# A change to a kernel

A Trainium2 kernel in raw Bass. Each change is traced through the code before it is run; then its result is given, and at the end why.

## The inputs

From the reference program:

~~~python
D_MODEL = 1024
BATCH = 1
SEQ = 512
DEPTH = 2
NORM_EPS = 1e-6
D_FF = 2816
FFN_RES_SCALE = 0.5
A_HEADS = 8
A_HEAD_DIM = 64
A_PATTERNS = ((128, 1), (512, 4), (2048, 16))
A_BLOCK = 128
B_HEADS = 4
B_HEAD_DIM = 128
B_CONV = 4
B_CHUNK = 64
C_D_INNER = 2 * D_MODEL
C_HEAD_DIM = 64
C_HEADS = C_D_INNER // C_HEAD_DIM
C_GROUPS = 4
C_STATE = 128
C_CONV = 4
C_CHUNK = 64
A_WIDTH = A_HEADS * A_HEAD_DIM
B_WIDTH = B_HEADS * B_HEAD_DIM
EVEN_IN = 3 * A_WIDTH + 4 * B_WIDTH + 2 * B_HEADS
C_XBC = C_D_INNER + 2 * C_GROUPS * C_STATE
ODD_IN = C_D_INNER + C_XBC + C_HEADS
N_EVEN = (DEPTH + 1) // 2
N_ODD = DEPTH // 2
HEAD_DIM = 64
FOX_HEADS = 6
DIFF_HEADS = 4
DIFF_QK_DIM = 32
DIFF_V_DIM = 64
DSA_HEADS = 6
DSA_KV_DIM = 64
IDX_HEADS = 4
IDX_DIM = 64
DSA_TOPK = 256
ROPE_THETA = 500000.0
ROPE_FRACTION = 4
Q_BLOCK = 128
FFN_HIDDEN = -(-8 * D_MODEL // (3 * 256)) * 256
MIX_WIDTH = FOX_HEADS * HEAD_DIM + DIFF_HEADS * DIFF_V_DIM + DSA_HEADS * HEAD_DIM
def setup_inputs(seed=0):
    out = dict(first_inputs(seed))
    for name, value in second_inputs(seed + 1).items():
        if name != "x":
            out[name + "_2"] = value
    return out
def setup_inputs(seed=0):
    import zlib
    import numpy as np
    out = dict(_drawn_inputs(seed))
    spreads = {}
    factors = {'odd_conv_b': 3.718,
     'attn_norm_2': 8.0,
     'fox_qn_2': 8.0,
     'fox_kn_2': 8.0,
     'diff_qn_2': 8.0,
     'diff_kn_2': 8.0,
     'diff_lq1_2': 4.202,
     'diff_lk1_2': 4.935,
     'diff_lq2_2': 8.0,
     'diff_lk2_2': 8.0,
     'diff_subln_2': 8.0,
     'dsa_qn_2': 8.0,
     'dsa_kn_2': 8.0,
     'ffn_norm_2': 8.0}
    for name, (base, spread) in spreads.items():
        noise = np.random.default_rng([zlib.crc32(name.encode()), seed]).standard_normal(out[name].shape)
        drawn = base * np.exp(spread * noise) if base else spread * noise
        out[name] = jnp.asarray(drawn.astype(out[name].dtype))
    for name, factor in factors.items():
        out[name] = (out[name] * factor).astype(out[name].dtype)
    return out
~~~

## The kernel

This version passes the check below. Parts that the changes do not touch are left out, as marked.

~~~python
import numpy as np
from contextlib import ExitStack
import concourse.bass as bass
from concourse import mybir
from concourse.alu_op_type import AluOpType as ALU
ACT = mybir.ActivationFunctionType
F32 = mybir.dt.float32
F32R = mybir.dt.float32r
AX = mybir.AxisListType.X
P = 128
S = 512
D = 1024
FF = 2816
NJ = FF // P
# ... lines 15 to 31 stand in the diff
class Idle:
    def step(self, *args, **kw):
        return self
    matmul = transpose = activation = copy = mul = tensor_tensor = tensor_scalar = tensor_copy = step
    scalar_tensor_tensor = reciprocal = tensor_reduce = tensor_tensor_reduce = step
    max = match_replace = dma_start = then_inc = step
class Engine:
# ... lines 39 to 42 left out
    def wait_ge(self, *step):
        if self.sems is None:
            return
        name, value = self.book[step]
        if value > self.seen.get(name, 0):
            self.seen[name] = value
            self.e.wait_ge(self.sems[name], value)
    def up(self, *step, also=(), by=1):
        name = step[0]
        self.count[name] = self.count.get(name, 0) + by
        for s in (step, *also):
            assert self.sems or s not in self.book, s
            self.book[s] = (name, self.count[name])
        return (self.sems[name] if self.sems else None), by
# ... lines 57 to 60 left out
    def advance(self, k=1):
        for _ in range(k):
            for line in list(self.beside):
                g, name, pace, _ = line
# ... lines 65 to 75 left out
class Ring:
    def __init__(self, items):
        self.items, self.n = list(items), 0
    def next(self):
        self.n += 1
        return self.items[(self.n - 1) % len(self.items)]
# ... lines 82 to 88 stand in the diff
        for name, n in plan:
            place[name] = at
            assert n % 8 == 0
# ... lines 92 to 97 stand in the diff
        self.banks = [ctx.enter_context(nc.psum_tensor(f"ps{i}", [P, 512], F32)) for i in range(8)]
# ... lines 99 to 110 stand in the diff
        self.tiles, self.first = [], {}
        self.kinds = stage_table(a)
        for n, st in enumerate(self.kinds):
            self.first[n] = len(self.tiles)
            self.tiles += st["tiles"]
        self.even, self.odd = Even(self), Odd(self)
        self.mix = {6: Mix(self, 0), 8: Mix(self, 1)}
    def cp(self, c, n=1):
        return self.CPt[:, c:c + n]
    def rp(self, c, n):
        return self.RPt[:, c:c + n]
    def kc(self, c, n=128):
        return self.KCt[:, c:c + n]
    def sm(self, n):
        o = self.small
        self.small += n
        assert self.small <= 1600
        return self.SMt[:, o:o + n]
    def halves(self, off, nf):
        return [self.ARr[:, off + y * nf * S:off + (y + 1) * nf * S].rearrange("p (f s) -> p f s", s=S) for y in range(2)]
    def take(self, use, b, freed):
        old, self.freed[b], self.bank[use] = self.freed.get(b), freed, b
        return b, old
    def ps(self, *use):
# ... lines 135 to 146 stand in the diff
def held_groups(nk, n, hold=1):
    kg = 2 if n > 256 else 4 if n > 128 else 8
    groups = list(range(0, nk, kg))
# ... lines 150 to 156 left out
def stage_table(a):
    def out(w, nk):
        return by_rows(w, nk, 0, 512) + by_rows(w, nk, 512, 512)
    def ffn(wg, wu, wd, row, factor):
# ... lines 161 to 163 left out
        return dict(kind="ffn", nk=NJ, row=row, factor=factor, tiles=tiles + out(wd, NJ))
    nw, st = a["norm_w"], []
    for l in range(2):
        f1, f2 = (ffn(*(a[n][l, x] for n in ("ffn_w_gate", "ffn_w_up", "ffn_w_down")), nw[l, 4 * x + 1:4 * x + 2], 0.5)
# ... lines 168 to 172 left out
            mid = dict(kind="even", nk=8, row=nw[0, 3:4], factor=1.0, tiles=tiles)
# ... lines 174 to 178 left out
            mid = dict(kind="odd", nk=16, row=nw[1, 3:4], factor=1.0, tiles=tiles + out(a["odd_w_out"][0], 16))
        st += [f1, mid, f2]
    for l in range(2):
        w, tiles = a["w_in_2"][l], []
        for c0, n in PIECES:
            tiles += by_rows(w, 8, c0, n)
        st.append(dict(kind="mix", nk=8, row=None, factor=None, tiles=tiles + out(a["w_out_2"][l], 8)))
        gu = a["w_gate_up_2"][l]
        st.append(ffn(gu[:, 0:FF], gu[:, FF:2 * FF], a["w_down_2"][l], None, None))
    return st
def split_hi(q, M, upto):
# ... lines 190 to 198 stand in the diff
        t = q.split
        q.split += 1
        h, l = M.split_of(t)
        q.wait_ge("w_hi", t)
        q.e.tensor_tensor(l, M.raw_of(t), h.bitcast(F32), ALU.subtract).then_inc(*q.up("w_lo", t))
def feed_act(q, M, y=0, steps=1):
    q.advance()
    split_hi(q, M, q.tile + 1 + AHEAD - y)
    q.tile += 1
    q.advance(steps - 1)
def feed_dve(q, M, y=0, steps=1):
    q.advance()
    split_lo(q, M, q.tile + 1 + AHEAD - y)
    q.tile += 1
    q.advance(steps - 1)
def feed_rows(feed, q, M, nk, n, hold=1, fine=False):
    kg, order = held_groups(nk, n, hold)
    for held in order:
        for y in range(len(held)):
            feed(q, M, y, 2 * kg if fine else 1)
def pe_cols(q, M, n, tag, f0, x, nk, ready, ring, freed, after=None):
    bs = [M.take(("acc", n, tag, f0 + j), ring.next(), freed(f0 + j)) for j in range(2)]
    for k0 in range(0, nk, 4):
# ... lines 222 to 224 left out
        wh, wl = M.weights(t)
        for j in range(2):
            b, old = bs[j]
            bank, f = M.banks[b][:, :], f0 + j
# ... lines 229 to 243 left out
def pe_rows(q, M, n, tag, x, nk, w, ready, ring, freed, hold=1, fine=False):
    bs = [M.take(("acc", n, tag, m), ring.next(), freed(m)) for m in range(4)]
    kg, order = held_groups(nk, w, hold)
    for held in order:
        ts = []
        for _ in held:
            if not fine:
                q.advance()
            ts.append(q.tile)
            q.tile += 1
        ks = [(k0 + y, y, t) for k0, t in zip(held, ts) for y in range(kg)]
        ends = held[-1] + kg == nk
        turns = [(m, z) for m in range(4) for z in ks] if ends else [(m, z) for z in ks for m in range(4)]
        for i, (m, (k, y, t)) in enumerate(turns):
            b, old = bs[m]
            if fine and i % 2 == 0:
                q.advance()
            bank, ms = M.banks[b][:, 0:w], slice(m * P, (m + 1) * P)
            wh, wl = M.weights(t)
            q.wait_ge("w_lo", t)
            q.wait_ge(*ready(k))
            if k == 0 and old:
                q.wait_ge(*old)
            q.e.matmul(bank, x[0][:, k, ms], wh[:, y, :], start=(k == 0), stop=False)
            q.e.matmul(bank, x[0][:, k, ms], wl[:, y, :], start=False, stop=False)
            mm = q.e.matmul(bank, x[1][:, k, ms], wh[:, y, :], start=False, stop=(k == nk - 1))
            used = (("w_used", t),) if m == 3 and y == kg - 1 else ()
            if k == nk - 1:
                mm.then_inc(*q.up("acc", n, tag, m, also=used))
            elif used:
                mm.then_inc(*q.up("acc", n, tag, m, "used", t, also=used))
def pe_turn(q, M, n, tag, src, ready, order, freed):
    bs = [M.take((tag, n, f), b, freed(f)) for f, b in order]
    for m in range(4):
        for (f, _), (b, old) in zip(order, bs):
            for step in ready(m):
                q.wait_ge(*step)
            if m == 0 and old:
                q.wait_ge(*old)
# ... lines 283 to 446 stand in the diff
        for _ in range(4):
            feed_act(q, M)
        for f in (j, j + 1):
            v = M.scr[5 + f % 4]
            q.wait_ge("acc", n, "g", f)
            if f >= 4:
                q.wait_ge("f_lo", n, f - 4)
            q.e.activation(v, M.ps("acc", n, "g", f)[:, :], ACT.Silu).then_inc(*q.up("f_silu", n, f))
            q.wait_ge("f_mul", n, f)
# ... lines 456 to 460 left out
        for _ in range(4):
# ... lines 462 to 466 left out
            q.e.tensor_tensor(v, M.ps("acc", n, "u", f)[:, :], v, ALU.mult).then_inc(*q.up("f_mul", n, f))
            q.wait_ge("f_hi", n, f)
            q.e.tensor_tensor(gl[:, f, :], v, gh[:, f, :].bitcast(F32), ALU.subtract).then_inc(*q.up("f_lo", n, f))
# ... lines 470 to 472 left out
    for step in ready:
# ... lines 474 to 506 left out
    for _ in range(4):
        yield
def conv_act(q, M, n, j, taps, bias):
    acc = M.scr[j % 4]
# ... lines 511 to 513 left out
    q.e.mul(acc, M.ps("acc", n, "c", j)[:, :], M.cp(taps + 4 * j + 3)).then_inc(*q.up("c_mul", n, j))
# ... lines 515 to 518 left out
    acc, x = M.scr[j % 4], M.ps("acc", n, "c", j)
# ... lines 520 to 528 left out
    freed = ("c_ev_d", n, j) if j % 2 else ("c_ev_a", n, j)
    b, old = M.take(("c_tp", n, j), ring.next(), freed)
# ... lines 531 to 534 left out
        mm = q.e.transpose(M.banks[b][:, c * P:(c + 1) * P], M.scr[j % 4][:, c * P:(c + 1) * P], M.IDN)
# ... lines 536 to 545 left out
    begun, at = [], 0
    while at < len(units) or any(y is not None for y in begun[-5:]):
        ready = at < len(units) and all(name in q.ended for name in units[at]["needs"])
# ... lines 549 to 555 left out
        b, old = M.take(("at_s", n, x), rs.next(), ("at_m", n, x))
        wide = max((u["i"] + 1) * P, 256)
        (qh, ql), (kh, kl) = u["q"], u["k"](wide)
        for step in u["ready"]:
# ... lines 560 to 685 left out
        A, R, X = M.AR, M.ARr, M.X
# ... lines 687 to 693 left out
        M.small = M.SM0
# ... lines 695 to 730 left out
        for step in (("c_ev_a", n, 6), ("c_ev_d", n, 7)) if c == 0 else (("nm_d", n, "r", c - 1),):
# ... lines 732 to 804 left out
    b, old = M.take(("gt_p", n), ring.next(), ("gt_a", n, "el"))
# ... lines 806 to 811 left out
def delta_pe(q, M, E, n, ring):
    e = q.e
    def bank(c, name, freed):
        b, old = M.take(("d_p", c, name), ring.next(), freed)
# ... lines 816 to 826 left out
    for c in range(4):
# ... lines 828 to 840 left out
        B = bank(c, "b1", ("d_v", c, "am"))
# ... lines 842 to 844 left out
        B = bank(c, "bd", ("d_a", c, "qdt"))
        q.wait_ge("d_v", c, "qd")
        turned(B, c, "bd", qq)
        B = bank(c, "b2", ("d_v", c, "qk"))
# ... lines 849 to 851 left out
        B = bank(c, "b3", ("d_a", c, "at"))
# ... lines 853 to 855 left out
        B = bank(c, "b4", ("d_a", c, "xx"))
        q.wait_ge("d_v", c, "x0")
        turned(B, c, "b4", E.Xi)
        for s in range(1, 7):
            yield
            B = bank(c, ("l1", s), ("d_a", c, "y", s))
# ... lines 862 to 875 left out
        B = bank(c, "bw", ("d_a", c, "wt"))
# ... lines 877 to 880 left out
        B = bank(c, "bv", ("d_v", c, "vn"))
# ... lines 882 to 891 left out
        if c < 3:
            B = bank(c, "bs", ("d_v", c, "st"))
            q.wait_ge("d_g", c, "kd")
            per_head(B, c, "bs", E.KD, E.VN)
        B = bank(c, "bo", ("d_a", c, "ob"))
# ... lines 897 to 916 left out
        e.activation(E.Dm, E.Dm, ACT.Exp, scale=-1.0).then_inc(*q.up("d_a", c, "em"))
# ... lines 918 to 999 left out
def delta_pool(q, M, E, n):
    e = q.e
    for c in range(4):
# ... lines 1003 to 1029 left out
        q.wait_ge("d_a", c, "at")
# ... lines 1031 to 1041 left out
def even_pe(q, M, n):
    E, x, xr = M.even, (M.XH, M.XL), x_ready(n)
    ring, side = Ring(range(6)), Ring((6, 7))
# ... lines 1045 to 1051 stand in the diff
    pe_rows(q, M, n, "z0", x, 8, 260, xr, ring, lambda m: ("z_a", n, 0, m))
    pe_rows(q, M, n, "z1", x, 8, 260, xr, ring, lambda m: ("gt_d", n, "gt", m))
    q.along(gates_pe(q, M, E, n, side))
# ... lines 1055 to 1061 left out
    for _ in at_pe(q, M, n, E.units(n), E.bufs, Ring((0, 1)), Ring((2,)), Ring((3,))):
        q.advance(2)
    q.finish()
    def src(m, f):
        return (E.OB if f > 3 else E.OA)[:, m, f % 4 * P:(f % 4 + 1) * P]
# ... lines 1067 to 1073 stand in the diff
    q.e.dma_start(E.KE, M.a["consts_e"]).then_inc(*q.up("econst", n, by=16))
    def evac(j):
# ... lines 1076 to 1085 left out
    for z, (c0, w) in enumerate(((0, 260), (260, 252))):
# ... lines 1087 to 1089 left out
            q.e.activation(E.ZB[:, m, c0:c0 + w], M.ps("acc", n, f"z{z}", m)[:, 0:w],
                           ACT.Silu).then_inc(*q.up("z_a", n, z, m))
    q.along(norms_act(q, E, n))
    q.along(gates_act(q, M, E, n))
    for tag, dst, scale in (("q", E.QA, 0.125), ("k", E.KA, 1.0)):
# ... lines 1095 to 1099 left out
                q.e.mul(dst[0][:, f, :], M.ps("acc", n, tag, f)[:, :], scale).then_inc(*q.up("qk_hi", n, tag, f))
# ... lines 1101 to 1103 left out
        q.e.copy(E.VA[:, m, :], M.ps("acc", n, "va", m)[:, :]).then_inc(*q.up("va_a", n, m))
    q.finish()
    q.along(delta_act(q, M, E, n))
    for _ in at_act(q, M, n, E.units(n), E.bufs):
# ... lines 1108 to 1139 left out
        q.e.tensor_copy(E.GT[:, m, :], M.ps("acc", n, "z1", m)[:, 252:260]).then_inc(*q.up("gt_d", n, "gt", m))
    q.along(norms_dve(q, E, n))
    q.along(gates_dve(q, M, E, n))
    for tag, dst, scale in (("q", E.QA, 0.125), ("k", E.KA, 1.0)):
# ... lines 1144 to 1148 left out
                q.e.scalar_tensor_tensor(dst[1][:, f, :], M.ps("acc", n, tag, f)[:, :], scale,
                                         dst[0][:, f, :].bitcast(F32), ALU.mult,
                                         ALU.subtract).then_inc(*q.up("qk_lo", n, tag, f))
# ... lines 1152 to 1154 left out
        q.e.tensor_copy(E.VA[:, m, :], M.ps("acc", n, "va", m)[:, :]).then_inc(*q.up("va_d", n, m))
# ... lines 1156 to 1160 left out
    for _ in at_dve(q, M, n, E.units(n), E.bufs):
# ... lines 1162 to 1182 left out
    for _ in delta_pool(q, M, E, n):
# ... lines 1184 to 1191 left out
        A, X = M.AR, M.X
# ... lines 1193 to 1195 left out
        M.small = M.SM0
# ... lines 1197 to 1204 left out
        self.junk = [piece(13), piece(14)]
# ... lines 1206 to 1242 left out
    b, old = M.take(("dc_p", n), ring.next(), ("dc_a", n, "et"))
# ... lines 1244 to 1251 left out
    e, ring = q.e, Ring(range(8))
# ... lines 1253 to 1384 left out
def ssd_pool(q, M, O, n):
# ... lines 1386 to 1391 left out
    for x in range(17):
        if x < 16:
            c, g = SSD[x]
            xd, xe, xs = O.xd[x % 3], O.xe[x % 3], O.XS[:, c, g * 512:(g + 1) * 512]
# ... lines 1396 to 1400 left out
        if x:
            x1 = x - 1
            c, g = SSD[x1]
            xs, y = O.XS[:, c, g * 512:(g + 1) * 512], O.y[x1 % 3]
# ... lines 1405 to 1411 left out
            e.tensor_tensor(y, y, xs, ALU.add).then_inc(*q.up("s_g", x1, "y"))
# ... lines 1413 to 1416 left out
def odd_pe(q, M, n):
    O, x, xr = M.odd, (M.XH, M.XL), x_ready(n)
    ring, side = Ring(range(6)), Ring((6, 7))
# ... lines 1420 to 1426 stand in the diff
    q.along(decay_pe(q, M, O, n, side))
    for z in range(1, 4):
        pe_rows(q, M, n, f"z{z}", x, 8, 512, xr, ring, lambda m: ("z_a", n, z, m))
    q.finish()
    ssd_pe(q, M, O, n)
# ... lines 1432 to 1438 stand in the diff
        if 2 <= j < 22:
            dst = O.XS if j < 18 else O.BK
# ... lines 1441 to 1455 left out
            q.e.activation(O.Z[:, m, z * 512:(z + 1) * 512], M.ps("acc", n, f"z{z}", m)[:, :],
                           ACT.Silu).then_inc(*q.up("z_a", n, z, m))
# ... lines 1458 to 1467 left out
def odd_dve(q, M, n):
    O = M.odd
    def evac(j):
        if 2 <= j < 22:
            dst = O.XS if j < 18 else O.BK
# ... lines 1473 to 1485 left out
                q.e.tensor_tensor(O.D3[:, m, :], M.ps("acc", n, "dt", m)[:, 0:32], M.rp(R_ODT, 32),
                                  ALU.add).then_inc(*q.up("dt", n, m))
# ... lines 1488 to 1506 left out
def odd_pool(q, M, n):
    O = M.odd
    for j in range(16, 24):
        dst = O.BT[:, j - 16, :] if j < 20 else O.CT[:, j - 20, :]
# ... lines 1511 to 1516 left out
FQ, FK, DQ, DK, IQ, IK, SQ, SK = 0, 3, 6, 8, 10, 12, 13, 16
# ... lines 1518 to 1530 left out
        A, R, X = M.AR, M.ARr, M.X
# ... lines 1532 to 1535 left out
        at = 4 * Q_N
# ... lines 1537 to 1548 left out
        M.small = M.SM0
# ... lines 1550 to 1552 left out
        for name, _, n, _ in self.scales:
# ... lines 1554 to 1630 left out
    for _ in range(steps):
# ... lines 1632 to 1671 left out
        freed = ("t_lo", n, f) if f < IQ or f > IK else ("t_ix_d" if f % 2 else "t_ix_a", n, f)
        b, old = M.take(("t_p", n, f), ring.next(), freed)
        for step in ready:
# ... lines 1675 to 1685 left out
    for f, _ in blocks:
# ... lines 1687 to 1698 left out
    for f, _ in blocks:
# ... lines 1700 to 1717 left out
        elif name in BEFORE:
# ... lines 1719 to 1769 left out
    for _ in range(6):
# ... lines 1771 to 1787 left out
    for _ in range(11 + MORE):
# ... lines 1789 to 1819 left out
    e.activation(X.c3, M.kc(K_CAUS, 512), ACT.Copy, scale=0.0).then_inc(*q.up("c_z", n, 0))
# ... lines 1821 to 1839 left out
    b, old = M.take(("c_p", n), ring.next(), ("c_rest", n))
# ... lines 1841 to 1869 left out
        W, acc = (i + 1) * P, X.sel[i]
# ... lines 1871 to 1905 left out
        W = (i + 1) * P
# ... lines 1907 to 1920 left out
        W = (i + 1) * P
# ... lines 1922 to 1946 left out
def subnorm_dve(q, X, n):
# ... lines 1948 to 1953 left out
    q.e.tensor_scalar(X.NO, X.NO, 1.0 / 64, EPS, ALU.mult, ALU.add).then_inc(*q.up("no", n, "eps"))
    yield
    yield
    q.wait_ge("no_a", n, "rt")
    q.e.reciprocal(X.NO, X.NO).then_inc(*q.up("no", n, "rec"))
# ... lines 1959 to 1966 left out
ENDS = {Q_IQ: ("index",), Q_DV: ("d",), Q_FV: ("gates",), Q_FQ: ("fq",), Q_FK: ("fk",), Q_SQ: ("s",)}
def mix_pe(q, M, n):
    X, xr = M.mix[n], x_ready(n)
# ... lines 1970 to 1976 stand in the diff
            q.along(g, name, n)
        if c0 == Q_DV:
            q.along(at_pe(q, M, n, X.units(M, n), X.bufs, rs, rt, ro), "attention", n, pace=0.5)
    rs.items, rt.items, ro.items = [4, 0, 1, 2], [5, 3], [6]
    q.ended.add(("product", n))
    q.finish("attention", n)
# ... lines 1983 to 1989 stand in the diff
    for c0, w in PIECES:
        feed_rows(feed_act, q, M, 8, w, fine=True)
        for m in range(4):
            q.wait_ge("acc", n, ("pj", c0), m)
            q.e.copy(X.PJ[:, m, c0:c0 + w], M.ps("acc", n, ("pj", c0), m)[:, 0:w]).then_inc(*q.up("pj", n, c0, m))
# ... lines 1995 to 2009 left out
def mix_dve(q, M, n):
    X = M.mix[n]
    for name, src, w, f in X.scales:
# ... lines 2013 to 2015 left out
    for c0, w in PIECES:
        feed_rows(feed_dve, q, M, 8, w, fine=True)
# ... lines 2018 to 2027 left out
    for f in range(8):
        q.wait_ge("o_hi", n, f)
        q.e.tensor_tensor(ol[:, f, :], M.ps("o_tp", n, f)[:, :], oh[:, f, :].bitcast(F32),
                          ALU.subtract).then_inc(*q.up("o_lo", n, f))
    out_dve(q, M, n)
def mix_pool(q, M, n):
    X = M.mix[n]
    def part(name):
        for _ in part_pool(q, M, X, n, name):
# ... lines 2037 to 2039 left out
    for c in range(4):
        v = X.OD[:, c, :].rearrange("p (h d) -> p h d", d=64)
        q.wait_ge("no", n, "o", c)
        q.e.tensor_tensor(v, v, M.rp(X.r0 + L_SUB, 64).unsqueeze(1).broadcast_to((P, 4, 64)),
# ... lines 2044 to 2050 stand in the diff
    q.wait_ge("in")
    join_act(q, M, -1)
    for n, st in enumerate(M.kinds):
# ... lines 2054 to 2063 left out
def sp(q, M):
    e, a = q.e, M.a
    e.dma_start(M.H, a["x"].rearrange("b (m p) d -> p (b m) d", p=P)).then_inc(*q.up("in", "x", by=16))
    e.dma_start(M.KCt[:, :], a["consts"]).then_inc(*q.up("in", "consts", by=16))
    e.dma_start(M.CPt[:, 0:C_N], a["colp"]).then_inc(*q.up("in", "colp", by=16))
    e.dma_start(M.RPt[:, 0:R_N], a["rowp"].partition_broadcast(P)).then_inc(*q.up("in", by=16))
    rows = {M.first[n] + (len(st["tiles"]) - 4 if st["kind"] == "even" else 8): n for n, st in enumerate(M.kinds)
            if st["row"] is not None}
    done = None
    for t, (src, nk, width) in enumerate(M.tiles):
# ... lines 2074 to 2088 stand in the diff
        e.dma_start(M.out[0, m * P:(m + 1) * P, :], M.H[:, m, :]).then_inc(*q.up("out", m, by=16))
    q.wait_ge("out", 3)
def build(nc, a, out):
    ctx = ExitStack()
    with ctx:
        M = Mem(nc, ctx, a, out)
# ... lines 2095 to 2101 left out
        M.freed, M.bank = {}, {}
        block = ctx.enter_context(nc.Block())
        @block.tensor
        def _(e):
            pe(Engine(e, book, sems), M)
        @block.scalar
        def _(e):
            act(Engine(e, book, sems), M)
        @block.vector
        def _(e):
            dve(Engine(e, book, sems), M)
        @block.gpsimd
        def _(e):
            pool(Engine(e, book, sems), M)
        @block.sync
        def _(e):
            sp(Engine(e, book, sems), M)
def constants():
# ... lines 2120 to 2122 left out
    c[:, K_TRI:K_TRI + P] = p[:, None] <= p[None, :]
    c[:, K_ONE:K_ONE + P] = 1
# ... lines 2125 to 2130 stand in the diff
    ce = np.zeros((P, E_N), np.float32)
    ce[:, E_M1:E_M1 + P] = level(1)
# ... lines 2133 to 2170 left out
def program(nc, arrays):
    a = {k: nc.dram_tensor("in_" + k, list(x.shape), F32, kind="ExternalInput").ap() for k, x in arrays.items()}
    out = nc.dram_tensor("out_y", [1, S, D], F32, kind="ExternalOutput").ap()
    build(nc, a, out)
# ... lines 2175 to 2181 stand in the diff
    return r.results[0]["out_y"]
~~~

## The check

Each version is built for the chip and then run in the instruction-level simulator with its race detector on. The run must end, and the outputs must be finite and agree with the reference within bounds. A version can fail by a data race, a semaphore race, a deadlock, NaN or inf, wrong values, a read of memory that it has not written, or a refusal by the build. The simulator fills memory that was never written with NaN and refuses most reads of bytes that still belong to an earlier tile.

## Change 1, to the kernel above

~~~diff
--- before.py
+++ after.py
@@ -15,17 +15,16 @@
 EPS = 1e-6
 BIG = 1e30
 LOW = -3e38
-RAW = 4
-SPL = 3
+SLOTS = 6
 SLOT = 1024
 AHEAD = 2
-HOLD = 2
+HOLD = 4
 C_PRE, C_ECONV, C_OCONV, C_OBIAS, C_ONORM, C_HNORM, C_N = 0, 80, 128, 224, 248, 264, 265
 R_EA, R_EDT, R_OA, R_ODT, R_DSK, R_L = 0, 4, 8, 40, 72, 104
 L_FB, L_FQ, L_FK, L_DQ, L_DK, L_SUB, L_SQ, L_SK, L_LQ1, L_LK1, L_LQ2, L_LK2, L_N = (
     0, 6, 70, 134, 166, 198, 262, 326, 390, 422, 454, 486, 518)
 R_N = R_L + 2 * L_N
-K_ID, K_TRI, K_ONE, K_LOW, K_CAUS, K_R64, K_R32, K_SEL, K_N = (0, 128, 256, 384, 512, 1024, 1088, 1120, 1128)
+K_ID, K_TRI, K_ONE, K_LOW, K_CAUS, K_R64, K_R32, K_SEL, K_EPS, K_N = (0, 128, 256, 384, 512, 1024, 1088, 1120, 1126, 1128)
 E_M1, E_LV, E_CM, E_N = 0, 128, 896, 1408
 Q_FQ, Q_FK, Q_FV, Q_FF, Q_DQ, Q_DK, Q_DV, Q_SQ, Q_SK, Q_SV, Q_IQ, Q_IK, Q_IW, Q_N = (
     0, 384, 768, 1152, 1158, 1414, 1670, 1926, 2310, 2374, 2438, 2694, 2758, 2762)
@@ -82,7 +81,7 @@
 class Mem:
     def __init__(self, nc, ctx, a, out):
         self.a, self.out = a, out
-        plan = (("H", 4 * D), ("X", 8192), ("W", RAW * SLOT), ("WS", SPL * 2 * SLOT), ("AR", 25088), ("CP", C_N + 7),
+        plan = (("H", 4 * D), ("X", 8192), ("WS", SLOTS * 2 * SLOT), ("AR", 25088), ("CP", C_N + 7),
                 ("RP", R_N + 4), ("KC", K_N), ("WR", D), ("SM", 1600))
         at, place, size = -(-nc.sbuf_base // 32) * 32, {}, dict(plan)
         ctx.enter_context(nc.sbuf_tensor("all", [P, sum(n for _, n in plan) + 8], F32))
@@ -92,6 +91,7 @@
             at += 4 * n
         def put(name, where, dt):
             return nc.alloc_sbuf_tensor_at(name, [P, size[where]], dt, offset=place[where])
+        size["W"], place["W"] = size["WS"], place["WS"]
         Ht, self.X, self.W, self.AR, self.CPt, self.RPt, self.KCt, self.WR, self.SMt = (
             put("f_" + n, n, F32) for n in ("H", "X", "W", "AR", "CP", "RP", "KC", "WR", "SM"))
         self.Xr, self.WS, self.ARr = (put("r_" + n, n, F32R) for n in ("X", "WS", "AR"))
@@ -99,12 +99,13 @@
         self.H = Ht[:, :].rearrange("p (m d) -> p m d", m=4)
         self.XH = self.Xr[:, 0:4096].rearrange("p (f s) -> p f s", s=S)
         self.XL = self.Xr[:, 4096:8192].rearrange("p (f s) -> p f s", s=S)
-        self.XN = self.AR[:, 0:4096].rearrange("p (m d) -> p m d", m=4)
+        self.XNs = {kind: self.AR[:, at:at + 4096].rearrange("p (m d) -> p m d", m=4) for kind, at in (
+            ("ffn", 11264), ("even", 10240), ("odd", 0), ("mix", 8192))}
         self.SC = self.AR[:, 20480:25088]
         self.scr = [self.SC[:, i * 512:(i + 1) * 512] for i in range(9)]
         self.IDN, self.TRI, self.ONE = self.kc(K_ID), self.kc(K_TRI), self.kc(K_ONE)
         self.small = 0
-        self.ss8, self.ss4, self.ss42, self.rst, self.wm = (self.sm(n) for n in (8, 4, 4, 8, 1))
+        self.ss0, self.ss1, self.rt, self.ss2, self.rst, self.wm = (self.sm(n) for n in (4, 4, 4, 4, 8, 1))
         self.st_nm, self.st_l, self.st_r = self.sm(24), self.sm(24), self.sm(24)
         self.SM0 = self.small
         self.freed, self.bank = {}, {}
@@ -135,12 +136,12 @@
         return self.banks[self.bank[use]]
     def raw_of(self, t):
         src, nk, width = self.tiles[t]
-        o = t % RAW * SLOT
+        o = t % SLOTS * 2 * SLOT
         return self.W[:, o:o + nk * width]
     def split_of(self, t):
         src, nk, width = self.tiles[t]
-        o = t % SPL * 2 * SLOT
-        return self.WS[:, o:o + nk * width], self.WS[:, o + SLOT:o + SLOT + nk * width]
+        o = t % SLOTS * 2 * SLOT
+        return self.WS[:, o + SLOT:o + SLOT + nk * width], self.WS[:, o:o + nk * width]
     def weights(self, t):
         width = self.tiles[t][2]
         return [x.rearrange("p (k n) -> p k n", n=width) for x in self.split_of(t)]
@@ -190,9 +191,7 @@
     while q.split < min(upto, len(M.tiles)):
         t = q.split
         q.split += 1
-        q.wait_ge(f"w_raw{t % RAW}", t)
-        if t >= SPL:
-            q.wait_ge("w_used", t - SPL)
+        q.wait_ge(f"w_raw{t % SLOTS}", t)
         q.e.copy(M.split_of(t)[0], M.raw_of(t)).then_inc(*q.up("w_hi", t))
 def split_lo(q, M, upto):
     while q.split < min(upto, len(M.tiles)):
@@ -283,164 +282,269 @@
             mm = q.e.transpose(M.banks[b][:, m * P:(m + 1) * P], src(m, f), M.IDN)
             if m == 3:
                 mm.then_inc(*q.up(tag, n, f))
-def tmps_of(M, n):
-    return M.scr if M.kinds[n]["kind"] == "even" else [M.X[:, i * 512:(i + 1) * 512] for i in range(6)]
-def act_square0(q, M, n):
-    if M.kinds[n]["row"] is None:
+def has_row(M, n):
+    return n >= 0 and M.kinds[n]["row"] is not None
+def junk_of(M, n):
+    kind = M.kinds[n]["kind"]
+    return [M.AR[:, 4096:4608], M.AR[:, 4608:5120]] if kind == "odd" else M.scr[5:7] if kind == "ffn" else M.scr[0:2]
+def xn_of(M, n):
+    return M.XNs["odd" if n < 0 else M.kinds[n]["kind"]]
+def half0_act(q, M, n):
+    if not has_row(M, n):
         return
-    tmps = tmps_of(M, n)
+    junk = junk_of(M, n)
     for m in range(4):
         q.wait_ge("acc", n, "o0", m)
         if m >= 2:
-            q.wait_ge("j_sq", n, m - 2, 0)
-        q.e.activation(tmps[m % 2], M.ps("acc", n, "o0", m)[:, :], ACT.Square,
-                       accum_out=M.ss8[:, 2 * m:2 * m + 1]).then_inc(*q.up("j_sq", n, m, 0))
+            q.wait_ge("j_sq0", n, m - 2)
+        q.e.activation(junk[m % 2], M.ps("acc", n, "o0", m)[:, :], ACT.Square,
+                       accum_out=M.ss0[:, m:m + 1]).then_inc(*q.up("j_sq0", n, m))
     q.e.activation(M.wm, M.rp(0, 1), ACT.Sqrt)
-def join_act(q, M, n):
-    row = n >= 0 and M.kinds[n]["row"] is not None
-    for x in range(10):
-        if n >= 0 and x in (2, 3):
-            split_hi(q, M, q.tile + x - 1)
+def half0_dve(q, M, n):
+    if has_row(M, n):
+        f2 = M.kinds[n]["factor"] ** 2
+        q.wait_ge("j_sq0", n, 3)
+        q.e.tensor_scalar(M.ss0, M.ss0, 1.0 / (D * f2), EPS / f2, ALU.mult, ALU.add).then_inc(*q.up("j_ms", n))
+    else:
         for m in range(4):
-            s = x - m
-            if s == 0 and row:
-                q.wait_ge("acc", n, "o1", m)
-                q.wait_ge("j_sq", n, (m - 2) % 4, 0 if m < 2 else 1)
-                q.e.activation(tmps_of(M, n)[m % 2], M.ps("acc", n, "o1", m)[:, :], ACT.Square,
-                               accum_out=M.ss8[:, 2 * m + 1:2 * m + 2]).then_inc(*q.up("j_sq", n, m, 1))
-            elif s == 1 and row:
-                q.wait_ge("j_ms", n, m, 0)
-                q.e.activation(M.ss4[:, m:m + 1], M.ss4[:, m:m + 1], ACT.Sqrt).then_inc(*q.up("j_rt", n, m, 0))
-            elif s == 3 and n < 9:
-                for step in (("in",), ("in",)) if n < 0 else (("j_h0", n, m), ("j_h1", n, m)):
-                    q.wait_ge(*step)
-                if n >= 0:
-                    q.wait_ge("acc", n, "o1", 3)
-                q.e.activation(M.XN[:, m, :], M.H[:, m, :], ACT.Square,
-                               accum_out=M.ss42[:, m:m + 1]).then_inc(*q.up("j_sq", n, m, 2))
-            elif s == 4 and n < 9:
-                q.wait_ge("j_ms", n, m, 1)
-                q.e.activation(M.ss42[:, m:m + 1], M.ss42[:, m:m + 1], ACT.Sqrt).then_inc(*q.up("j_rt", n, m, 1))
-            elif s == 5 and n < 9:
-                q.wait_ge("j_rs", n, m, 1)
-                q.e.mul(M.XN[:, m, 0:512], M.H[:, m, 0:512], M.rst[:, m:m + 1]).then_inc(*q.up("j_xa", n, m))
+            hv = M.H[:, m, 0:512]
+            q.wait_ge("acc", n, "o0", m)
+            q.e.tensor_tensor(hv, M.ps("acc", n, "o0", m)[:, :], hv, ALU.add).then_inc(*q.up("j_h0", n, m))
+def norm_act(q, M, n, m):
+    if not has_row(M, n):
+        return
+    f2 = M.kinds[n]["factor"] ** 2
+    q.wait_ge("acc", n, "o1", m)
+    q.e.activation(xn_of(M, n)[:, m, 0:512], M.ps("acc", n, "o1", m)[:, :], ACT.Square,
+                   accum_out=M.ss1[:, m:m + 1]).then_inc(*q.up("j_sq1", n, m))
+    q.wait_ge("j_ms", n)
+    q.wait_ge("j_sq1", n, m)
+    q.e.activation(M.rt[:, m:m + 1], M.ss1[:, m:m + 1], ACT.Sqrt, bias=M.ss0[:, m:m + 1],
+                   scale=1.0 / (D * f2)).then_inc(*q.up("j_rt1", n, m))
+def norm_dve(q, M, n, m):
+    if n < 0:
+        return
+    if not has_row(M, n):
+        hv = M.H[:, m, 512:D]
+        q.wait_ge("acc", n, "o1", m)
+        q.e.tensor_tensor(hv, M.ps("acc", n, "o1", m)[:, :], hv, ALU.add).then_inc(*q.up("j_h0", n, m, 1,
+                                                                                         also=(("j_h1", n, m),)))
+        return
+    xn = xn_of(M, n)
+    q.wait_ge("j_rt1", n, m)
+    q.e.reciprocal(M.rst[:, 4 + m:5 + m], M.rt[:, m:m + 1]).then_inc(*q.up("j_rs1", n, m))
+    q.wait_ge("j_rs1", n, m)
+    q.wait_ge("row", n)
+    for h in (1, 0):
+        hs = slice(h * 512, (h + 1) * 512)
+        q.e.scalar_tensor_tensor(xn[:, m, hs], M.ps("acc", n, f"o{h}", m)[:, :], M.rst[:, 4 + m:5 + m], M.WR[:, hs],
+                                 ALU.mult, ALU.mult).then_inc(*q.up("j_nb", n, m, h))
+    q.wait_ge("j_nb", n, m, 0)
+    q.e.tensor_tensor(M.H[:, m, 0:512], M.H[:, m, 0:512], xn[:, m, 0:512], ALU.add).then_inc(*q.up("j_h0", n, m))
+def join_pool(q, M, n):
+    if not has_row(M, n):
+        return
+    for m in range(4):
+        q.wait_ge("j_nb", n, m, 1)
+        q.e.tensor_tensor(M.H[:, m, 512:D], M.H[:, m, 512:D], xn_of(M, n)[:, m, 512:D],
+                          ALU.add).then_inc(*q.up("j_h1", n, m))
+def next_act(q, M, n, m):
     if n == 9:
         return
-    q.e.activation(M.wm, M.rp(0, 1), ACT.Silu)
-    for f in range(8):
-        if f == 0 and n >= 0:
-            q.wait_ge("j_h0", n, 3)
-            q.wait_ge("j_h1", n, 3)
-        q.wait_ge("j_tp", n, f)
-        q.e.mul(M.XH[:, f, :], M.ps("j_tp", n, f)[:, :], M.cp(C_PRE + (n + 1) * 8 + f)).then_inc(*q.up("j_xh", n, f))
-def join_dve(q, M, n):
-    row = n >= 0 and M.kinds[n]["row"] is not None
-    if row:
-        f2 = M.kinds[n]["factor"] ** 2
-        tmps = tmps_of(M, n)[2:]
-    for x in range(10):
-        if n >= 0 and x in (2, 3):
-            split_lo(q, M, q.tile + x - 1)
-        for m in range(4):
-            s = x - m
-            if s == 0 and row:
-                q.wait_ge("j_sq", n, m, 0)
-                q.wait_ge("j_sq", n, m, 1)
-                q.e.tensor_tensor(M.ss4[:, m:m + 1], M.ss8[:, 2 * m:2 * m + 1], M.ss8[:, 2 * m + 1:2 * m + 2],
-                                  ALU.add).then_inc(*q.up("j_ms", n, m, "sum"))
-                q.wait_ge("j_ms", n, m, "sum")
-                q.e.tensor_scalar(M.ss4[:, m:m + 1], M.ss4[:, m:m + 1], 1.0 / (D * f2), EPS / f2, ALU.mult,
-                                  ALU.add).then_inc(*q.up("j_ms", n, m, 0))
-            elif s == 1 and row:
-                q.wait_ge("j_rt", n, m, 0)
-                q.e.reciprocal(M.rst[:, 4 + m:5 + m], M.ss4[:, m:m + 1]).then_inc(*q.up("j_rs", n, m, 0))
-            elif s == 2 and row:
-                for h in range(2):
-                    i = (2 * m + h) % len(tmps)
-                    old = 2 * m + h - len(tmps)
-                    q.wait_ge("j_rs", n, m, 0)
-                    q.wait_ge("row", n)
-                    if old >= 0:
-                        q.wait_ge("j_h1" if old % 2 else "j_h0", n, old // 2)
-                    q.e.scalar_tensor_tensor(tmps[i], M.ps("acc", n, f"o{h}", m)[:, :], M.rst[:, 4 + m:5 + m],
-                                             M.WR[:, h * 512:(h + 1) * 512], ALU.mult,
-                                             ALU.mult).then_inc(*q.up("j_nb", n, m, h))
-                    if h == 0:
-                        q.wait_ge("j_nb", n, m, 0)
-                        q.e.tensor_tensor(M.H[:, m, 0:512], M.H[:, m, 0:512], tmps[i],
-                                          ALU.add).then_inc(*q.up("j_h0", n, m))
-            elif s == 2 and n >= 0:
-                for h in range(2):
-                    hv = M.H[:, m, h * 512:(h + 1) * 512]
-                    q.wait_ge("acc", n, f"o{h}", m)
-                    q.e.tensor_tensor(hv, M.ps("acc", n, f"o{h}", m)[:, :], hv,
-                                      ALU.add).then_inc(*q.up("j_h0", n, m, h, also=((f"j_h{h}", n, m),)))
-            elif s == 3 and n < 9:
-                q.wait_ge("j_sq", n, m, 2)
-                q.e.tensor_scalar(M.ss42[:, m:m + 1], M.ss42[:, m:m + 1], 1.0 / D, EPS, ALU.mult,
-                                  ALU.add).then_inc(*q.up("j_ms", n, m, 1))
-            elif s == 4 and n < 9:
-                q.wait_ge("j_rt", n, m, 1)
-                q.e.reciprocal(M.rst[:, m:m + 1], M.ss42[:, m:m + 1]).then_inc(*q.up("j_rs", n, m, 1))
-            elif s == 5 and n < 9:
-                q.wait_ge("j_rs", n, m, 1)
-                q.e.tensor_scalar(M.XN[:, m, 512:D], M.H[:, m, 512:D], M.rst[:, m:m + 1], None,
-                                  ALU.mult).then_inc(*q.up("j_xb", n, m))
+    xn = xn_of(M, n)
+    if n < 0:
+        q.wait_ge("in")
+    else:
+        q.wait_ge("j_h0", n, m)
+        q.wait_ge("j_h1", n, m)
+        q.wait_ge("acc", n, "o1", m)
+    q.e.activation(xn[:, m, :], M.H[:, m, :], ACT.Square, accum_out=M.ss2[:, m:m + 1]).then_inc(*q.up("j_sq2", n, m))
+    q.wait_ge("j_sq2", n, m)
+    q.e.activation(M.ss2[:, m:m + 1], M.ss2[:, m:m + 1], ACT.Sqrt, bias=M.kc(K_EPS, 1),
+                   scale=1.0 / D).then_inc(*q.up("j_rt2", n, m))
+    q.wait_ge("j_rs2", n, m)
+    q.e.mul(xn[:, m, 0:512], M.H[:, m, 0:512], M.rst[:, m:m + 1]).then_inc(*q.up("j_xa", n, m))
+def next_dve(q, M, n, m):
+    if n == 9:
+        return
+    q.wait_ge("j_rt2", n, m)
+    q.e.reciprocal(M.rst[:, m:m + 1], M.ss2[:, m:m + 1]).then_inc(*q.up("j_rs2", n, m))
+    q.wait_ge("j_rs2", n, m)
+    q.e.tensor_scalar(xn_of(M, n)[:, m, 512:D], M.H[:, m, 512:D], M.rst[:, m:m + 1], None,
+                      ALU.mult).then_inc(*q.up("j_xb", n, m))
+def turned_pe(q, M, n, h):
+    if n == 9:
+        return
+    bs = [M.take(("j_tp", n, h, b), 4 * h + b, ("j_xl", n, 2 * b + 1, h)) for b in range(4)]
+    for m in (2 * h, 2 * h + 1):
+        for f in range(8):
+            b, old = bs[f // 2]
+            q.wait_ge("j_xb" if f > 3 else "j_xa", n, m)
+            if old:
+                q.wait_ge(*old)
+            c0 = f % 2 * 256 + m % 2 * P
+            mm = q.e.transpose(M.banks[b][:, c0:c0 + P], xn_of(M, n)[:, m, f * P:(f + 1) * P], M.IDN)
+            if m % 2 and f % 2:
+                mm.then_inc(*q.up("j_tp", n, h, f, also=(("j_tp", n, h, f - 1),)))
+def turned_act(q, M, n, h):
     if n == 9:
         return
     for f in range(8):
-        q.wait_ge("j_xh", n, f)
-        q.e.scalar_tensor_tensor(M.XL[:, f, :], M.ps("j_tp", n, f)[:, :], M.cp(C_PRE + (n + 1) * 8 + f),
-                                 M.XH[:, f, :].bitcast(F32), ALU.mult, ALU.subtract).then_inc(*q.up("j_xl", n, f))
-def join_pool(q, M, n):
-    if n < 0 or M.kinds[n]["row"] is None:
-        return
-    tmps = tmps_of(M, n)[2:]
-    for m in range(4):
-        q.wait_ge("j_nb", n, m, 1)
-        q.e.tensor_tensor(M.H[:, m, 512:D], M.H[:, m, 512:D], tmps[(2 * m + 1) % len(tmps)],
-                          ALU.add).then_inc(*q.up("j_h1", n, m))
-def join_pe(q, M, n):
+        q.wait_ge("j_tp", n, h, f)
+        q.e.mul(M.XH[:, f, h * 256:h * 256 + 256], M.ps("j_tp", n, h, f // 2)[:, f % 2 * 256:f % 2 * 256 + 256],
+                M.cp(C_PRE + (n + 1) * 8 + f)).then_inc(*q.up("j_xh", n, f, h))
+def turned_dve(q, M, n, h):
     if n == 9:
         return
-    if n < 0:
-        order = list(range(8))
-    else:
-        order = [M.bank["acc", n, f"o{h}", m] for m in range(4) for h in range(2)]
-    bs = {f: M.take(("j_tp", n, f), order[f], ("j_xl", n, f)) for f in range(8)}
-    for m, f in [(m, f) for m in range(4) for f in range(6)] + [(m, f) for f in (6, 7) for m in range(4)]:
-        b, old = bs[f]
-        q.wait_ge("j_xb" if f > 3 else "j_xa", n, m)
-        if m == 0 and old:
+    for f in range(8):
+        xs = slice(h * 256, h * 256 + 256)
+        q.wait_ge("j_xh", n, f, h)
+        q.e.scalar_tensor_tensor(M.XL[:, f, xs], M.ps("j_tp", n, h, f // 2)[:, f % 2 * 256:f % 2 * 256 + 256],
+                                 M.cp(C_PRE + (n + 1) * 8 + f), M.XH[:, f, xs].bitcast(F32), ALU.mult,
+                                 ALU.subtract).then_inc(*q.up("j_xl", n, f, h, also=(("j_xl", n, f),) if h else ()))
+def join_act(q, M, n):
+    t = q.tile + (HOLD if n >= 0 else 0)
+    if n >= 0:
+        split_hi(q, M, t)
+    q.tile = t
+    for m in range(4):
+        norm_act(q, M, n, m)
+        if m == 2:
+            turned_act(q, M, n, 0)
+        split_hi(q, M, t + 1 + m if m != 2 else t + 2)
+        next_act(q, M, n, m)
+        split_hi(q, M, t + 1 + m)
+    if n < 9:
+        q.e.activation(M.wm, M.rp(0, 1), ACT.Silu)
+    turned_act(q, M, n, 1)
+def join_dve(q, M, n):
+    t = q.tile + (HOLD if n >= 0 else 0)
+    if n >= 0:
+        split_lo(q, M, t)
+    q.tile = t
+    for m in range(4):
+        norm_dve(q, M, n, m)
+        if m == 2:
+            turned_dve(q, M, n, 0)
+        split_lo(q, M, t + 1 + m if m != 2 else t + 2)
+        next_dve(q, M, n, m)
+        split_lo(q, M, t + 1 + m)
+    turned_dve(q, M, n, 1)
+def out_bank(h, m):
+    return m // 2 * 4 + h * 2 + m % 2
+def out_pe(q, M, n, x, ready):
+    nk, row = M.kinds[n]["nk"], M.kinds[n]["row"]
+    freed = [lambda m, h=h: ("j_nb", n, m, h) if row is not None else (f"j_h{h}", n, m) for h in range(2)]
+    pe_rows(q, M, n, "o0", x, nk, 512, ready, Ring(out_bank(0, m) for m in range(4)), freed[0])
+    bs = [M.take(("acc", n, "o1", m), out_bank(1, m), freed[1](m)) for m in range(4)]
+    def product(m, k, t):
+        b, old = bs[m]
+        bank, ms = M.banks[b][:, :], slice(m * P, (m + 1) * P)
+        wh, wl = M.weights(t)
+        q.wait_ge("w_lo", t)
+        q.wait_ge(*ready(k))
+        if k == 0 and old:
             q.wait_ge(*old)
-        mm = q.e.transpose(M.banks[b][:, m * P:(m + 1) * P], M.XN[:, m, f * P:(f + 1) * P], M.IDN)
-        if m == 3:
-            mm.then_inc(*q.up("j_tp", n, f))
-def out_pe(q, M, n, x, ready, ring):
-    nk, row = M.kinds[n]["nk"], M.kinds[n]["row"]
-    for h in range(2):
-        pe_rows(q, M, n, f"o{h}", x, nk, 512, ready, ring,
-                lambda m: ("j_nb", n, m, h) if row is not None else (f"j_h{h}", n, m), HOLD if h else 1)
-    join_pe(q, M, n)
+        q.e.matmul(bank, x[0][:, k, ms], wh[:, k % 2, :], start=(k == 0), stop=False)
+        q.e.matmul(bank, x[0][:, k, ms], wl[:, k % 2, :], start=False, stop=False)
+        mm = q.e.matmul(bank, x[1][:, k, ms], wh[:, k % 2, :], start=False, stop=(k == nk - 1))
+        used = (("w_used", t),) if m == 3 and k % 2 else ()
+        if k == nk - 1:
+            mm.then_inc(*q.up("acc", n, "o1", m, also=used))
+        elif used:
+            mm.then_inc(*q.up("acc", n, "o1", m, "used", t, also=used))
+    t0 = q.tile
+    q.tile += nk // 2
+    held = nk - 2 * HOLD
+    for k in range(held):
+        for m in range(4):
+            product(m, k, t0 + k // 2)
+    for m in range(4):
+        for k in range(held, nk):
+            if m == 3 and k == held + HOLD:
+                turned_pe(q, M, n, 0)
+            product(m, k, t0 + k // 2)
 def out_act(q, M, n):
     nk = M.kinds[n]["nk"]
     feed_rows(feed_act, q, M, nk, 512)
-    act_square0(q, M, n)
-    feed_rows(feed_act, q, M, nk, 512, HOLD)
+    half0_act(q, M, n)
+    for _ in range(nk // 2 - HOLD):
+        feed_act(q, M)
     join_act(q, M, n)
 def out_dve(q, M, n):
     nk = M.kinds[n]["nk"]
     feed_rows(feed_dve, q, M, nk, 512)
-    feed_rows(feed_dve, q, M, nk, 512, HOLD)
+    half0_dve(q, M, n)
+    for _ in range(nk // 2 - HOLD):
+        feed_dve(q, M)
     join_dve(q, M, n)
+def first_cols(q, M, n, x, specs, ring, freed, after=None):
+    bs = {(tag, f0 + j): M.take(("acc", n, tag, f0 + j), ring.next(), freed(tag, f0 + j)) for tag, f0 in specs
+          for j in range(2)}
+    t0 = q.tile
+    q.tile += 4
+    for h in range(2):
+        for i in range(4):
+            tag, f0 = specs[i // 2]
+            t = t0 + i
+            if h == 0 and i == 3:
+                turned_pe(q, M, n - 1, 1)
+            wh, wl = M.weights(t)
+            for j in range(2):
+                b, old = bs[tag, f0 + j]
+                bank, f = M.banks[b][:, h * 256:h * 256 + 256], f0 + j
+                for y in range(4):
+                    k = i % 2 * 4 + y
+                    xs = [v[:, k, h * 256:h * 256 + 256] for v in x]
+                    js = slice(j * P, (j + 1) * P)
+                    q.wait_ge("w_lo", t)
+                    q.wait_ge("j_xl", n - 1, k, h)
+                    if k == 0 and h == 0 and old:
+                        q.wait_ge(*old)
+                    q.e.matmul(bank, wh[:, y, js], xs[0], start=(k == 0), stop=False)
+                    q.e.matmul(bank, wh[:, y, js], xs[1], start=False, stop=False)
+                    mm = q.e.matmul(bank, wl[:, y, js], xs[0], start=False, stop=(k == 7))
+                    if h and k == 7:
+                        mm.then_inc(*q.up("acc", n, tag, f, also=(("w_used", t),) if j else ()))
+                    elif h and y == 3 and j:
+                        mm.then_inc(*q.up("acc", n, tag, f, "used", also=(("w_used", t),)))
+                if h and i % 2 and after:
+                    after(f)
+def first_rows(q, M, n, tag, x, w, ring, freed):
+    bs = [M.take(("acc", n, tag, m), ring.next(), freed(m)) for m in range(4)]
+    t0 = q.tile
+    q.tile += 4
+    for h in range(2):
+        for i in range(4):
+            t = t0 + i
+            if h == 0 and i == 3:
+                turned_pe(q, M, n - 1, 1)
+            wh, wl = M.weights(t)
+            for k in (2 * i, 2 * i + 1):
+                for m in (2 * h, 2 * h + 1):
+                    b, old = bs[m]
+                    bank, ms = M.banks[b][:, 0:w], slice(m * P, (m + 1) * P)
+                    q.wait_ge("w_lo", t)
+                    q.wait_ge("j_xl", n - 1, k, h)
+                    if k == 0 and old:
+                        q.wait_ge(*old)
+                    q.e.matmul(bank, x[0][:, k, ms], wh[:, k % 2, :], start=(k == 0), stop=False)
+                    q.e.matmul(bank, x[0][:, k, ms], wl[:, k % 2, :], start=False, stop=False)
+                    mm = q.e.matmul(bank, x[1][:, k, ms], wh[:, k % 2, :], start=False, stop=(k == 7))
+                    used = (("w_used", t),) if m == 3 and k % 2 else ()
+                    if k == 7:
+                        mm.then_inc(*q.up("acc", n, tag, m, also=used))
+                    elif used:
+                        mm.then_inc(*q.up("acc", n, tag, m, "used", t, also=used))
 def x_ready(n):
     return lambda k: ("j_xl", n - 1, k)
 def ffn_pe(q, M, n):
     ring = Ring(range(8))
-    for j in range(0, NJ, 2):
+    first_cols(q, M, n, (M.XH, M.XL), [("g", 0), ("u", 0)], ring, lambda tag, f: ("f_silu" if tag == "g" else "f_mul", n, f))
+    for j in range(2, NJ, 2):
         pe_cols(q, M, n, "g", j, (M.XH, M.XL), 8, x_ready(n), ring, lambda f: ("f_silu", n, f))
         pe_cols(q, M, n, "u", j, (M.XH, M.XL), 8, x_ready(n), ring, lambda f: ("f_mul", n, f))
-    out_pe(q, M, n, M.halves(0, NJ), lambda k: ("f_lo", n, k), ring)
+    out_pe(q, M, n, M.halves(0, NJ), lambda k: ("f_lo", n, k))
 def ffn_act(q, M, n):
     gh = M.halves(0, NJ)[0]
     for j in range(0, NJ, 2):
@@ -1045,7 +1149,8 @@
     def turn(j):
         if j >= 2:
             conv_turn_pe(q, M, n, j - 2, side, (("c_out", n, j - 2),))
-    for j in range(0, 12, 2):
+    first_cols(q, M, n, x, [("c", 0), ("c", 2)], ring, lambda tag, f: ("c_tap", n, f, 0), turn)
+    for j in range(4, 12, 2):
         pe_cols(q, M, n, "c", j, x, 8, xr, ring, lambda f: ("c_tap", n, f, 0), turn)
     turn(12)
     turn(13)
@@ -1067,7 +1172,7 @@
     o = M.halves(2048, 8)
     pe_turn(q, M, n, "o_tp", src, lambda m: (("o_n", n, m), ("at_done", n, m)), [(f, f) for f in range(8)],
             lambda f: ("o_lo", n, f))
-    out_pe(q, M, n, o, lambda k: ("o_lo", n, k), Ring(range(8)))
+    out_pe(q, M, n, o, lambda k: ("o_lo", n, k))
 def even_act(q, M, n):
     E = M.even
     q.wait_ge("acc", n - 1, "o1", 3)
@@ -1420,7 +1525,8 @@
     def turn(j):
         if 2 <= j < 22:
             conv_turn_pe(q, M, n, j - 2, side, (("c_out", n, j - 2),) if j < 18 else ())
-    for j in range(0, 24, 2):
+    first_cols(q, M, n, x, [("c", 0), ("c", 2)], ring, lambda tag, f: ("c_tap", n, f, 0), turn)
+    for j in range(4, 24, 2):
         pe_cols(q, M, n, "c", j, x, 8, xr, ring, lambda f: ("c_tap", n, f, 0), turn)
     pe_rows(q, M, n, "z0", x, 8, 512, xr, ring, lambda m: ("z_a", n, 0, m))
     pe_rows(q, M, n, "dt", x, 8, 32, xr, ring, lambda m: ("dt", n, m))
@@ -1432,7 +1538,7 @@
     for f0 in (0, 8):
         pe_turn(q, M, n, "y_tp", lambda m, f: O.Z[:, m, f * P:(f + 1) * P], lambda m: (("ys_d", n, "z", m),),
                 [(f0 + f, f) for f in range(8)], lambda f: ("y_lo", n, f))
-    out_pe(q, M, n, M.halves(8192, 16), lambda k: ("y_lo", n, k), Ring(range(8)))
+    out_pe(q, M, n, M.halves(8192, 16), lambda k: ("y_lo", n, k))
 def odd_act(q, M, n):
     O = M.odd
     def evac(j):
@@ -1970,7 +2076,10 @@
     ring, side = Ring(range(4)), Ring((7,))
     rs, rt, ro = Ring((4,)), Ring((5,)), Ring((6,))
     for c0, w in PIECES:
-        pe_rows(q, M, n, ("pj", c0), (M.XH, M.XL), 8, w, xr, ring, lambda m: ("pj", n, c0, m), fine=True)
+        if c0 == Q_IQ:
+            first_rows(q, M, n, ("pj", c0), (M.XH, M.XL), w, ring, lambda m: ("pj", n, c0, m))
+        else:
+            pe_rows(q, M, n, ("pj", c0), (M.XH, M.XL), 8, w, xr, ring, lambda m: ("pj", n, c0, m), fine=True)
         for name in ENDS.get(c0, ()):
             g = index_pe(q, M, X, n, side) if name == "index" else fgates_pe(q, M, X, n, side) if name == "gates" \
                 else part_pe(q, M, X, n, name, side)
@@ -1983,7 +2092,7 @@
     q.finish()
     pe_turn(q, M, n, "o_tp", X.out, lambda m: (("o_n", n, m), ("at_done", n, 11)), [(f, f) for f in range(8)],
             lambda f: ("o_lo", n, f))
-    out_pe(q, M, n, M.halves(0, 8), lambda k: ("o_lo", n, k), Ring(range(8)))
+    out_pe(q, M, n, M.halves(0, 8), lambda k: ("o_lo", n, k))
 def mix_act(q, M, n):
     X = M.mix[n]
     q.along(weights_act(q, M, X, n))
@@ -2044,7 +2153,7 @@
                           ALU.mult).then_inc(*q.up("o_n", n, c))
 def pe(q, M):
     q.wait_ge("in")
-    join_pe(q, M, -1)
+    turned_pe(q, M, -1, 0)
     for n, st in enumerate(M.kinds):
         {"ffn": ffn_pe, "even": even_pe, "odd": odd_pe, "mix": mix_pe}[st["kind"]](q, M, n)
 def act(q, M):
@@ -2074,15 +2183,15 @@
         if t in rows:
             n = rows[t]
             if done is not None:
-                q.wait_ge("j_nb", done, 3, 1)
+                q.wait_ge("j_nb", done, 3, 0)
             if M.kinds[n]["kind"] == "even":
                 q.wait_ge("d_p", 3, "bo")
             e.dma_start(M.WR[:, 0:D], M.kinds[n]["row"].partition_broadcast(P)).then_inc(*q.up("row", n, by=16))
             done = n
-        if t >= RAW:
-            q.wait_ge("w_lo", t - RAW)
+        if t >= SLOTS:
+            q.wait_ge("w_used", t - SLOTS)
         dst = M.raw_of(t).rearrange("p (k n) -> p k n", n=width)
-        e.dma_start(dst, src.rearrange("(k p) n -> p k n", p=P)).then_inc(*q.up(f"w_raw{t % RAW}", t, by=16))
+        e.dma_start(dst, src.rearrange("(k p) n -> p k n", p=P)).then_inc(*q.up(f"w_raw{t % SLOTS}", t, by=16))
     for m in range(4):
         q.wait_ge("j_h0", 9, m)
         q.wait_ge("j_h1", 9, m)
@@ -2125,6 +2234,7 @@
     c[:, K_LOW:K_LOW + P] = p[None, :] < p[:, None]
     for part in (0, 32, 64):
         c[part:part + 6, K_SEL:K_SEL + 6] = -np.eye(6)
+    c[:, K_EPS] = EPS
     def level(b):
         i, j = p[:, None], p[None, :]
         return ((i // (2 * b) == j // (2 * b)) & ((i // b) % 2 == 1) & ((j // b) % 2 == 0)).astype(np.float32)
@@ -2175,7 +2285,7 @@
 def kernel(**inputs):
     import concourse.bacc as bacc
     from concourse.bass_utils import run_bass_kernel_spmd
-    nc = bacc.Bacc("TRN2", target_bir_lowering=False, num_devices=1)
+    nc = bacc.Bacc("TRN2", target_bir_lowering=False, num_devices=1, dynamic_dma_scratch_size=1024)
     arrays = pack(inputs)
     program(nc, arrays)
     r = run_bass_kernel_spmd(nc, [{"in_" + k: x for k, x in arrays.items()}], core_ids=[0])
~~~

### Trace

1. Hunks in order.
- Constants: `SLOTS = 6`, `HOLD = 4`, `K_EPS` = 1126.
- `Mem`: raw `W` laid over `WS`; `XN` split by kind; small columns renamed.
- `raw_of`/`split_of`: raw and low share a slot's first half, high takes the second.
- `split_hi`: loses its `w_used` wait.
- Join: rewritten as `half0_*`, `norm_*`, `next_*`, `turned_*`, on new `j_*` steps.
- `out_pe`: fixed banks, with `turned_pe(…, 0)` inside the last product.
- `first_cols`/`first_rows`: run token halves, with `turned_pe(…, 1)` inside.
- Callers: ffn, even, odd, mix and `pe` changed.
- SP: slot reuse waits `w_used`; the row load waits `j_nb … 3, 0`.
- Constants gain EPS. DMA scratch becomes 1024.

2. Space. In floats: 4096 + 8192 + 12288 + 25088 + 272 + 1144 + 1128 + 1024 + 1600 = 54832, plus 8, is 219360 bytes. The Trainium skill (SBUF) gives 229376 active bytes per partition. With 1024 bytes of scratch about 8992 remain. All sizes divide by 8. The printed DMAs come from SP and ACT, so a small software-descriptor ring is no visible obstacle. `K_SEL` writes six columns, 1120 to 1125, so 1126 is free. Small columns: 4+4+4+4+8+1 = 25, the same as 8+4+4+8+1.

3. Slots. Can `split_hi` overwrite a high half still in use? Tile 6 takes slot 0. SP waits `w_used` of tile 0, and ACT waits that DMA through `w_raw0`, so the removed wait is implied. `split_lo` writes over raw in place, after `w_hi`, when ACT's copy has finished. Each `w_raw` semaphore has one DMA in flight, since tile t's needs tile t-6 used.

4. Slot deadlock. Let t be the next stage's first tile; t-4 to t-1 are held. Tiles t and t+1 need uses t-6 and t-5, already past. Tiles t+2 and t+3 need t-4 and t-3, used at m=3, k=held+1 and held+3. `turned_pe(…, 0)` sits at k=held+4. ACT splits tile t at m=0 and t+1 at m=1, and it splits t+2 only after `turned_act(…, 0)`. PE's remaining products need t-2 and t-1, split at the head of `join_act`. No cycle. The row load sits at first+8 or at an even stage's last four tiles; the join splits only up to t+3.

5. Join order across engines. ACT `norm_act(0)` needs `j_ms`, which `half0_dve` gives after `j_sq0` 3. DVE `norm_dve(0)` needs `j_rt1`, then gives `j_nb` and `j_h0`; Pool gives `j_h1`. `next_act(0)` waits both, then DVE's `j_rs2`. DVE's `split_lo` before it needs `w_hi` of t, which ACT issued before `next_act(0)`. `turned_act(0)` comes after `norm_act(2)`, and PE's turning needs only m=0 and 1. At n=-1 the norm parts return at once and tiles 0 to 3 are split. At n=9 `next_*` and `turned_*` return, and `j_h0` and, through `also`, `j_h1` exist for the output DMAs.

6. Does `xn` overwrite live operands? In ffn, `halves(0, 22)` puts the low part at 11264; `xn` ends at 15360, which is k 0 to 7. The m-major part reads k from 14 (18432 up), and `acc o1 0` follows every k below 14. The Trainium skill (PSUM) states that matmuls start and complete in program order. Even: operands end at 10240, where `xn` begins. Mix: 8192. Odd: operands begin at 8192, and `xn` and junk end at 5120. Junk for ffn is 23040 to 24064, beyond 22528. The tenants at even 10240 and mix 8192 are in left-out lines; the printed order places the o_tp sources before `acc o1`.

7. Does `xn` live until its second turning? ACT and DVE leave the join after `turned_*(…, 1)`, which waits `j_tp`. The `KE` DMA comes after that on ACT, and ffn's first `f_silu` waits `acc g`, issued in the h=1 pass. Within one m: ACT's square writes `xn` after `j_h0`/`j_h1`; DVE's upper-half write waits `j_rs2`, hence `j_rt2`. `WR` is last read at h=0 because the loop is `(1, 0)`, matching SP's new wait.

8. Banks. `out_bank`: o0 takes 0, 1, 4, 5; o1 takes 2, 3, 6, 7. Turning 0 takes 0 to 3, whose owners are m=0 and 1; `old` waits their `j_nb` or `j_h`. `first_cols` takes 0 to 3 against `("j_xl", n, 2b+1, 0)`, and turning 1 takes 4 to 7. Each `j_tp` increment comes at m odd, f odd, when all four blocks of a bank are written.

9. Does h=1's `start` damage h=0? It clears the bank's written-bits, not its data, and the h=0 group closed at k=7 in columns 0:256. Data stays. `after(f)` is indented inside `for j`, so it runs for f = 0, 1, 2, 3 and `turn(2)` is not lost. `turn(2)` waits `c_act 0`, whose `acc c 0` fired at h=1, i=1. The key `("acc", n, "g", 1, "used")` is unique per tag and f.

10. `first_rows` is taken only at `c0 == Q_IQ`. If that were not the first piece, PE would wait on `j_xl` before turning 1. `PIECES` is left out; `ENDS` lists Q_IQ first. Width 324, if it runs to Q_N, gives kg=2 and four tiles, as the loop expects.

11. `turned_act` for f=1 reads bank 0 columns 256:512 while `turned_dve` for f=0, released by `j_xh` 0, reads bank 0 columns 0:256. The earlier version had one bank per f. Nothing orders these two reads. The Trainium skill (PSUM) says ScalarE and VectorE reads of one bank and quadrant collide on the chip even at disjoint columns. Both are reads, so no byte depends on their order; whether the simulator's detector counts read against read is not shown.

12. Bias operands. `M.ss0[:, m:m+1]` is a [P,1] fp32 column after `j_ms`. Sqrt(ss1/(D·f2) + ss0) equals the former sum, with EPS/f2 inside ss0. `kc(K_EPS, 1)` arrives with `in`. Arithmetic is preserved.

13. Weighing. No deadlock, overwritten operand or unwritten read was found. The riskiest new writes, `xn` over ffn's low half, are closed by `held = nk - 2 * HOLD`. What stays open is the shared-bank read pair of step 11, a possible bank conflict under B that leaves values intact in a byte-level check. The forecast is a pass, with B the leading alternative.

Verdict before the run: it passes the check (chance of passing: 63 in 100).

### Result

The version failed with a data race.

~~~text
PsumBankConflict: PSUM bank conflict (core 0): DVE READ(ps0) and the earlier Activation READ(ps0) both use PSUM bank 0, partitions 0-31, and nothing orders them: the earlier instruction is Activation instruction #10 and engine DVE is only synchronized with Activation instructions through #9.
Prior Instruction I-19984 : ACT Activation out=[dt.float32r@r_X_58_set+512:[[8192, 128], [1, 256]]] in=[dt.float32@ps0_set+256:[[512, 128], [1, 256]], 0, dt.float32@f_CP_53_set+1:[[272, 128], [1, 1]], 0] func=ActivationFunctionType.Identity  update:S[j_xh]++1
Current Instruction I-24200 : DVE TensorScalarPtr wait:S[j_xh]>=1 out=[dt.float32r@r_X_58_set+4096:[[8192, 128], [1, 256]]] in=[dt.float32@ps0_set:[[512, 128], [1, 256]], dt.float32@f_CP_53_set:[[272, 128], [1, 1]], dt.float32@r_X_58_set:[[8192, 128], [1, 256]]] op0=AluOpType.mult reverse0=False op1=AluOpType.subtract reverse1=False apply_transpose=False is_tensor_scalar_addr=False is_scalar_tensor_tensor=True is_tensor_tensor_scan=False negate_second_output=False  update:S[j_xl]++1
~~~

## Trying a fix

Step 11 found it: DVE's f = 0 read of `ps0`, waiting `j_xh` >= 1, meets Activation #10, the f = 1 read at `ps0_set+256`; the wait orders Activation only through #9. Both reads must end before DVE enters the bank, so the wait must name `f | 1`.

~~~diff
--- before.py
+++ after.py
@@ -399,5 +399,5 @@
     for f in range(8):
         xs = slice(h * 256, h * 256 + 256)
-        q.wait_ge("j_xh", n, f, h)
+        q.wait_ge("j_xh", n, f | 1, h)
         q.e.scalar_tensor_tensor(M.XL[:, f, xs], M.ps("j_tp", n, h, f // 2)[:, f % 2 * 256:f % 2 * 256 + 256],
                                  M.cp(C_PRE + (n + 1) * 8 + f), M.XH[:, f, xs].bitcast(F32), ALU.mult,
~~~

Waiting for the odd f puts both ACT reads of a bank before either DVE read, in all banks and both halves. `turned_act` waits only on `j_tp`, never on `j_xl`, so no cycle arises, and `j_xl` still frees the bank after both engines. No count or space changes. The run stopped at the first join, so later faults may be hidden, chiefly tenants of the new `xn` ranges in left-out lines; a pass remains likelier. Chance of passing: 77 in 100.

The patched version passed the check.

The pass confirms that waiting for `f | 1` orders each bank's ACT and DVE reads, and that no later fault appears in this check; the patched version was not run on a chip. The patch cures the fault. It gives up DVE's even feature overlapping ACT's odd one, and keeps the packed banks. "must name `f | 1`" is too strong: the earlier one bank per feature also separated these reads. A wait before ACT's odd read for DVE's even one would order the pair too, so both ACT reads need not end before DVE enters the bank.

## Why change 1 failed

The deciding rule is in the PSUM page that step 11 cites: two engines on one bank and quadrant at once collide, reads against reads and disjoint columns included. That page measured error 1004 and mostly wrong data for overlapping colliding reads, so a chip would be exposed. Before the change, `M.ps("j_tp", n, f)` gave each feature its own bank, so DVE's wait for that feature's `j_xh` was enough.

The trace in hindsight. Step 11 found the exact pair, banks and columns, and cited the rule, then waived it: "Both are reads, so no byte depends on their order". The same PSUM page says colliding readers mostly get wrong data, so that sentence is false for the chip. Step 13's "leaves values intact in a byte-level check" leans on the same waiver.

The check runs a race detector, and that page counts such a pair of reads as a bank collision. With no ordering between ACT f=1 and DVE f=0, a data race should have been the forecast, not the leading alternative. The printed lines suffice: `f // 2` picks the bank in both functions, and DVE's only wait before the read in `turned_dve` of the failing version is `q.wait_ge("j_xh", n, f, h)`.

Step 8 went through the same packing for PE's writes and never asked about the two readers.

To carry over. When a change packs two results that had a bank each into one PSUM bank, recheck every pair of accesses, reads and writes alike, that two engines make to one 32-partition quadrant of that bank: a handshake per result no longer separates the engines, and even two reads at disjoint columns conflict unless something orders them.
